# A change to a kernel

A Trainium2 kernel in raw Bass. Each change is traced through the code before it is run; then its result is given, and at the end why.

## The inputs

From the reference program:

~~~python
D_MODEL = 1024
BATCH = 1
SEQ = 512
DEPTH = 1
CHUNK = 64
EPS = 1e-6
A_HEADS = 8
A_HEAD_DIM = 64
A_WIDTH = A_HEADS * A_HEAD_DIM
A_LEFT_CHUNKS = 8
A_MAX_REL = 128
B_HEADS = 8
B_KEY_DIM = 64
B_VAL_DIM = 64
B_KWIDTH = B_HEADS * B_KEY_DIM
B_VWIDTH = B_HEADS * B_VAL_DIM
C_HEADS = 8
C_Q_RANK = 256
C_KV_RANK = 128
C_NOPE = 64
C_ROPE = 32
C_V = 64
C_WIDTH = C_HEADS * C_V
C_QBLOCK = 128
ROPE_BASE = 10000.0
N_BRANCH = 3
BRANCH_WIDTH = 512
D_FF = 4 * D_MODEL
IN_SPLIT_SIZES = (A_WIDTH, A_WIDTH, A_WIDTH,
                  B_KWIDTH, B_KWIDTH, B_VWIDTH, B_VWIDTH,
                  C_Q_RANK, C_KV_RANK, C_ROPE,
                  N_BRANCH * D_MODEL)
IN_COLS = sum(IN_SPLIT_SIZES)
DEPTH_2 = 2
HEAD_DIM = 64
N_FOX_HEADS = D_MODEL // (2 * HEAD_DIM)
N_RET_HEADS = D_MODEL // (2 * HEAD_DIM)
FOX_WIDTH = N_FOX_HEADS * HEAD_DIM
RET_WIDTH = N_RET_HEADS * HEAD_DIM
MIX_WIDTH = FOX_WIDTH + RET_WIDTH
D_FF_2 = -(-8 * D_MODEL // (3 * 128)) * 128
CONV_WIDTH = 3
def setup_inputs(seed=0):
    out = dict(first_inputs(seed))
    for name, value in second_inputs(seed + 1).items():
        if name != "x":
            out[name + "_2"] = value
    return out
def setup_inputs(seed=0):
    import zlib
    import numpy as np
    out = dict(_drawn_inputs(seed))
    spreads = {}
    factors = {'rel_bias': 8.766,
     'mla_q_norm_g': 7.885,
     'mla_kv_norm_g': 6.112,
     'forget_bias_2': 25.696,
     'conv_b_2': 8.0,
     'ple_norm_w_2': 5.489,
     'hgrn_norm_g': 6.527}
    for name, (base, spread) in spreads.items():
        noise = np.random.default_rng([zlib.crc32(name.encode()), seed]).standard_normal(out[name].shape)
        drawn = base * np.exp(spread * noise) if base else spread * noise
        out[name] = __import__('jax').numpy.asarray(drawn.astype(out[name].dtype))
    for name, factor in factors.items():
        out[name] = (out[name] * factor).astype(out[name].dtype)
    return out
~~~

## The kernel

This version passes the check below. Parts that the changes do not touch are left out, as marked.

~~~python
import numpy as np
import concourse.bass as bass
from concourse import mybir
F32 = mybir.dt.float32
F32R = mybir.dt.float32r
U32 = mybir.dt.uint32
I32 = mybir.dt.int32
ALU = mybir.AluOpType
ACT = mybir.ActivationFunctionType
AX = mybir.AxisListType
P = 128
T = 512
D = 1024
KD = D // P
# ... lines 15 to 21 left out
LAYERS = 2
# ... lines 23 to 39 left out
N_PANELS = N_BLOCK1 + LAYERS * PER_LAYER
# ... lines 41 to 45 left out
for _name, _n in [("one", 1), ("eps", 1), ("gn_eps", 1), ("inv_freq", 1), ("mix_g", KD), ("ffn_g", KD), ("q_g", 2), ("kv_g", 1),
                  ("hgrn_g", 1), ("lb", PAIRS), ("mid_g", KD), ("final_g", KD), ("mid_attn", KD), ("attn_w", LAYERS * KD), ("ffn_w", LAYERS * KD),
                  ("ple_w", LAYERS * KD), ("f_bias", LAYERS), ("conv_b", LAYERS * FT2), ("conv_w", LAYERS * FT2 * 3)]:
# ... lines 49 to 51 left out
def build(nc, dram, out):
# ... lines 53 to 72 left out
    probs = sb("probs", [P, 2, T])
# ... lines 74 to 139 left out
    def attn_tiles(l):
        return (y_hi, y_lo, 4) if l else (act_hi, act_lo, 0)
# ... lines 142 to 147 left out
    def S(name, start=0):
# ... lines 149 to 181 left out
    with block as blk:
        @blk.sync
        def _(sp):
# ... lines 185 to 224 left out
            for l in range(LAYERS):
# ... lines 226 to 235 left out
        def _(pe):
# ... lines 237 to 585 left out
            for l in range(LAYERS):
                layer = l * PER_LAYER
                attn_in, attn_base = attn_tiles(l)[0:2], attn_tiles(l)[2]
# ... lines 589 to 691 left out
        def _(act):
# ... lines 693 to 742 left out
            def norm_tile(r, k, odd, gains, i0=0, dst=(act_hi, act_lo, 0)):
                norm_high(r, k, gains, i0, dst)
                norm_square(r, k, odd)
# ... lines 746 to 960 left out
            split_ahead(0, 0, N_O, 8, lambda k, odd: norm_tile(1, k, odd, "ffn_g"))
            three_more(0, 0, N_FF)
            norm_factor(1)
            def hidden_chunk(i, last, skip=0):
# ... lines 965 to 973 left out
                split_ahead(i * 8, i * 16, N_FF + 8, 8, lambda k, odd: norm_tile(2, k, odd, "mid_attn") if last else None)
# ... lines 975 to 981 left out
            for l in range(LAYERS):
# ... lines 983 to 1009 left out
                                act.dma_start(swapped[l][j][to:to + HD // 2, :], wab[at:at + HD // 2, p + (r_query, r_key)[j], :]
                                              ).then_inc(S(f"r_swap{j}"), 16)
                    def weights(qt):
                        if qt < 4:
                            high(half + p * 2, full + p * 4, N_BLOCK1 + O_R + LOOK + qt)
                    softmax_pair(pair + 8, weights, gates_r, -1.0)
                for p in range(PAIRS):
                    pair_f(p)
                act.wait_ge(gemm_done, full + panel_done(N_BLOCK1 + O_O - 1))
                for p in range(1, PAIRS):
                    act.dma_start(decay_tile[p][:, :, :], dram["decay"][p]).then_inc(S(f"decay_loaded{p}"), 16)
                for j in range(2):
                    high(half, full, N_BLOCK1 + O_O + LOOK + j)
                for p in range(PAIRS):
                    in_place(ACT.Silu, "r_g", "r_gsilu", l * 4 + p, wb[:, p + 4, :])
                ln_exp_table()
                for p in range(PAIRS):
                    act.wait_ge(S("r_pv"), l * 4 + (p + 1))
                    nc.scalar.copy(wa[:, p, :], ret_out[p % 2][:, :])
                    nc.scalar.activation(square_r(p), ret_out[p % 2][:, :], ACT.Square).then_inc(S("r_sq"), 1)
                for p in range(PAIRS):
                    act.wait_ge(S("r_var"), l * 4 + (p + 1))
                    factor(square_r(p), ret_bank[p], 1.0, "gn_eps").then_inc(S("r_rstd"), 1)
                for j in range(KD):
                    if j < KD - 2:
                        high(half, full, N_BLOCK1 + O_O + LOOK + 2 + j)
                    norm_tile(l * 3 + 3, j, j % 2, "ffn_w", l * KD)
                three_more(half, full, N_BLOCK1 + O_FFN[0])
                norm_factor(l * 3 + 3)
                act.dma_start(wv[:, 0:2, :], dram["p"][l]).then_inc(S("e_loaded"), 16)
                done = 0
                for ch, count in enumerate(CHUNKS2):
                    first = N_BLOCK1 + O_FFN[ch]
                    def two_tiles(i, skip=0):
                        for j in range(4):
                            if j >= skip:
                                high(half + i * 2, full + i * 4, first + LOOK + j)
                            if j % 2:
                                act.wait_ge(S("h_conv"), l * FT2 + i * 2 + (done + j // 2 + 1))
                                nc.scalar.activation(probs_t[:, 1, :], probs_t[:, 0, :],
                                                     ACT.Gelu).then_inc(S("h_gelu"), 1)
                                high_of_tile("h", l * FT2 + i * 2 + (done + j // 2), y_hi[:, i * 2 + j // 2, :],
                                             probs[:, 0, :])
                    if ch == 0:
                        two_tiles(0, 3)
                    with act.Fori(1 if ch == 0 else 0, count // 2) as i:
                        two_tiles(i)
                    if ch == 2:
                        ln_exp_table()
                    split_ahead(half, full, first + 2 * count, 8, None if ch < 2 else
                                lambda k, odd: norm_tile(l * 3 + 4, k, odd, "ple_w", l * KD))
                    if ch == 0:
                        act.wait_ge(S("e_loaded"), l * 16 + 16)
                        for k in range(2):
                            nc.scalar.copy(y_hi[:, 8 + k, :], wv[:, k, :]).then_inc(S("e_hi"), 1)
                    done += count
                for m in range(KD):
                    if m % 3 == 0:
                        high(half, full, N_BLOCK1 + O_PLE + LOOK + m // 3)
                    if m in (2, 5, 7):
                        act.wait_ge(gemm_done, full + panel_done(N_BLOCK1 + O_PLE + m // 3))
                    else:
                        act.wait_ge(S("e_done"), l * 5 + (1, 2, 0, 3, 4, 0, 5)[m])
                    settle(act)
                    nc.scalar.copy(wa[:, m, :], acc[:, ple_bank[m], :]).then_inc(S("e_free"), 1)
                    if m == 6:
                        act.drain().then_inc(acc_free, 2)
                act.drain().then_inc(acc_free, 1)
                three_more(half, full, N_BLOCK1 + O_GATE)
                norm_factor(l * 3 + 4)
                def last_norm(j):
                    act.wait_ge(S("norm_x"), 8 * KD - KD + j + 1)
                    settle(act)
                    if j < 6:
                        nc.scalar.activation(wb[:, j, :], x[:, j, :], ACT.Copy, scale=par("final_g", j)
                                             ).then_inc(S("norm_hi"), 1)
                    if j < KD - 1:
                        act.wait_ge(S("norm_added", 2), 8 * KD + j + 1)
                    square = probs_t[:, j % 2, :] if j < 5 else last_squares[j - 5]
                    nc.scalar.activation(square, x[:, j, :], ACT.Square).then_inc(S("norm_sq"), 1)
# ... lines 1090 to 1095 stand in the diff
                    if j == KD - 2 and l + 1 < LAYERS:
# ... lines 1097 to 1103 stand in the diff
                        high(half, full, N_BLOCK1 + PER_LAYER + LOOK + j)
                    norm_factor(l * 3 + 5)
                else:
                    last_norm(KD - 1)
            act.wait_ge(S("norm_sum"), 9)
            nc.scalar.activation(rstd[:, :], sc[:, 0, :], ACT.Ln, bias=par("eps"), scale=1.0 / D)
            act.drain()
            nc.scalar.activation(last_rstd, rstd[:, :], ACT.Exp, scale=-0.5).then_inc(S("norm_rstd"), 1)
            nc.scalar.activation(rstd[:, :], rstd[:, :], ACT.Exp, scale=-0.5).then_inc(S("last_rstd"), 1)
            for ready, i, k in (("out_ready", 2, 3), ("out_ready", 4, 5), ("out_ready_too", 2, 1), ("out_ready", 6, 7)):
                act.wait_ge(S(ready), i)
                act.dma_start(out[k * P:(k + 1) * P, :], wb[:, k, :]).then_inc(S("out_stored"), 16)
            act.wait_ge(S("out_stored"), 16 * KD)
        @blk.vector
        def _(dve):
            v = nc.vector
            dve.wait_ge(started, 1)
            def each(layer, first, count, body):
                fours = count // 4 if count >= 8 else 0
                if fours:
                    with dve.Fori(0, fours) as i:
                        for j in range(4):
                            body(layer + i * 4 + (first + j), (first + j) % 4, i * 4 + j)
                for j in range(4 * fours, count):
                    body(layer + (first + j), (first + j) % 4, j)
            def evacuate(layer, first, count, dst_of, signal=None):
                def one(n, slot, i):
                    dve.wait_ge(gemm_done, panel_done(n))
                    v.tensor_tensor(dst_of(i), acc[:, slot, :], rstd[:, :], ALU.mult).then_inc(acc_free, 1)
                    if signal:
                        dve.drain().then_inc(S(signal), 1)
                each(layer, first, count, one)
            def add_to_x(layer, first, normed=None):
                def one(n, slot, i):
                    dve.wait_ge(gemm_done, panel_done(n))
                    v.tensor_tensor(x[:, i, :], x[:, i, :], acc[:, slot, :], ALU.add).then_inc(acc_free, 1)
                    if normed:
                        dve.drain().then_inc(S("norm_x"), 1)
                        norm_tile(normed[0], i, slot % 2 ^ first % 2, *normed[1:])
                if normed:
                    norm_start(normed[0] == 2)
                each(layer, first, 8, one)
                if normed:
                    norm_end()
            def low_of_tile(name, k, src, hi, lo):
                dve.wait_ge(S(name + "_hi"), k + 1)
                v.tensor_tensor(lo, src, hi, ALU.subtract).then_inc(S(name + "_split"), 1)
                dve.drain()
            def norm_start(both=False):
                v.memset(probs[:, 0:2 if both else 1, :], 0.0)
                dve.drain()
            def norm_low(r, k, gains, i0=0, dst=(act_hi, act_lo, 0)):
                dve.wait_ge(S("norm_hi"), r * 8 + k + 1)
                hi, lo = (half[:, dst[2] + k, :] for half in dst[0:2])
                v.scalar_tensor_tensor(lo, x[:, k, :], par(gains, i0 + k), hi,
                                       ALU.mult, ALU.subtract).then_inc(S("norm_split"), 1)
            def norm_add(r, k, odd):
                dve.wait_ge(S("norm_sq"), r * 8 + k + 1)
                last = v.tensor_tensor(probs[:, 0, :], probs[:, 0, :], probs_t[:, odd, :], ALU.add)
                if r == 2:
                    last = v.tensor_tensor(probs[:, 1, :], probs[:, 1, :], mid_squares[odd], ALU.add)
                last.then_inc(S("norm_added", 2), 1)
            def norm_tile(r, k, odd, gains, i0=0, dst=(act_hi, act_lo, 0)):
                if gains:
                    norm_low(r, k, gains, i0, dst)
                norm_add(r, k, odd)
            def norm_end():
                dve.drain().then_inc(S("norm_total"), 1)
            def split_here(src, tile, done):
                v.tensor_copy(y_hi[:, tile, :], src)
                dve.drain()
                v.tensor_tensor(y_lo[:, tile, :], src, y_hi[:, tile, :], ALU.subtract).then_inc(S(done), 1)
            def copy_values(name, pair, bank):
                dve.wait_ge(S(name + "_vt"), pair + 1)
                v.tensor_copy(vcur[:, :, :], bank.rearrange("p (t f) -> p t f", f=P)).then_inc(S(name + "_v"), 1)
            def guest(n, slot, dst, signal=None):
                dve.wait_ge(gemm_done, panel_done(n))
                v.tensor_tensor(dst, acc[:, slot, :], rstd[:, :], ALU.mult).then_inc(acc_free, 1)
                dve.drain()
                if signal:
# ... lines 1184 to 1241 left out
            for k in range(KD):
# ... lines 1243 to 1246 left out
                norm_low(0, k, "mix_g")
            for k in range(KD):
                norm_add(0, k, k % 2)
# ... lines 1250 to 1253 left out
            gains = [params[:, PARAMS[name][0]:PARAMS[name][0] + KD] for name in ("mid_attn", "mid_g", "attn_w")]
# ... lines 1255 to 1355 left out
            def pair_b(p, last):
# ... lines 1357 to 1362 left out
                def collect(n):
# ... lines 1364 to 1368 left out
                    elif h < P:
                        mask = masks[:, n - 3, :].bitcast(U32).rearrange("p (o b h) -> p o b h", o=1, h=h)
                    for hh in range(2):
# ... lines 1372 to 1374 left out
                        elif h == 256:
                            last = v.tensor_copy(s_256[:, hh, :, :], bank.rearrange("p (i q) -> p i q", i=2))
                        elif h == P:
# ... lines 1378 to 1538 left out
            for l in range(LAYERS):
# ... lines 1540 to 1622 left out
                for p in range(PAIRS):
                    pair_f(p)
                def decayed(p):
                    pair = l * 4 + p
                    dve.wait_ge(S("r_vt"), pair + 1)
                    heads = value_bank.rearrange("p (h f) -> p h f", f=HD)
                    v.tensor_reduce(head_sums[:, :, 0], heads, AX.X, ALU.add, negate=True)
                    dve.drain()
                    v.scalar_tensor_tensor(v_ret[p % 2].rearrange("p t (h f) -> p (t h) f", f=HD),
                                           head_sums[:, :, :].broadcast_to([P, 2 * TT, HD]), 1.0 / HD, heads,
                                           ALU.mult, ALU.add).then_inc(S("r_v"), 1)
                    dve.wait_ge(S(f"decay_loaded{p}"), l * 16 + 16)
                    for u in range(8):
                        jt, hh = divmod(u, 2)
                        w = T - jt * P
                        dve.wait_ge(S("r_s"), pair * 8 + (u + 1))
                        v.tensor_tensor(s_ret[p % 2][hh][:, s_off[jt]:s_off[jt] + w], lev_bank[u % 4][:, 0:w],
                                        decay_tile[p][:, hh, 0:w], ALU.mult).then_inc(S("r_sfree", 4), 1)
                    dve.drain().then_inc(S("r_st", 1), 1)
                for p in range(PAIRS):
                    decayed(p)
                dve.wait_ge(S("r_gsilu"), l * 4 + 4)
                for p in range(PAIRS):
                    dve.wait_ge(S("r_sq"), l * 4 + (p + 1))
                    v.tensor_tensor(wb[:, p + 4, :], wb[:, p + 4, :], wa[:, p, :], ALU.mult)
                dve.drain()
                for p in range(PAIRS):
                    o = wa[:, p, :]
                    dve.wait_ge(S("r_rstd"), l * 4 + (p + 1))
                    v.tensor_tensor(o, wb[:, p + 4, :], square_r(p), ALU.mult)
                    dve.drain()
                    split_here(o, p + 4, "r_y")
                    dve.drain()
                add_to_x(layer, N_BLOCK1 + O_O, (l * 3 + 3, "ffn_w", l * KD))
                dve.wait_ge(S("norm_rstd"), l * 3 + 4)
                settle(dve)
                v.memset(padded[:, 0:2], 0.0)
                done = 0
                for ch, tiles in enumerate(CHUNKS2):
                    first = N_BLOCK1 + O_FFN[ch]
                    with dve.Fori(0, tiles // 2) as i:
                        for j in range(2):
                            n = layer + i * 4 + (first + 2 * j)
                            slot = (first + 2 * j) % 4
                            tile = l * FT2 + i * 2 + (done + j)
                            y_tile = i * 2 + j
                            conv = probs_t[:, 0, :]
                            dve.wait_ge(gemm_done, panel_done(n))
                            v.tensor_tensor(padded[:, 2:T + 2], acc[:, slot, :], rstd[:, :], ALU.mult).then_inc(acc_free, 1)
                            dve.drain()
                            v.tensor_scalar(conv, padded[:, 0:T], par("conv_w", tile * 3), par("conv_b", tile),
                                            ALU.mult, ALU.add)
                            dve.drain()
                            v.scalar_tensor_tensor(conv, padded[:, 1:T + 1], par("conv_w", tile * 3 + 1), conv,
                                                   ALU.mult, ALU.add)
                            dve.drain()
                            v.scalar_tensor_tensor(conv, padded[:, 2:T + 2], par("conv_w", tile * 3 + 2), conv,
                                                   ALU.mult, ALU.add).then_inc(S("h_conv"), 1)
                            dve.wait_ge(S("h_gelu"), tile + 1)
                            v.tensor_tensor(probs_t[:, 1, :], probs_t[:, 1, :], rstd[:, :], ALU.mult)
                            dve.drain()
                            dve.wait_ge(gemm_done, panel_done(n + 1))
                            v.tensor_tensor(probs[:, 0, :], acc[:, (slot + 1) % 4, :], probs_t[:, 1, :],
                                            ALU.mult).then_inc(acc_free, 1)
                            dve.drain().then_inc(S("h_h"), 1)
                            low_of_tile("h", tile, probs[:, 0, :], y_hi[:, y_tile, :], y_lo[:, y_tile, :])
                    add_to_x(layer, first + 2 * tiles, (l * 3 + 4, "ple_w", l * KD) if ch == 2 else None)
                    if ch == 0:
                        for k in range(2):
                            dve.wait_ge(S("e_hi"), l * 2 + (k + 1))
                            v.tensor_tensor(y_lo[:, 8 + k, :], wv[:, k, :], y_hi[:, 8 + k, :],
                                            ALU.subtract).then_inc(S("e_split"), 1)
                    done += tiles
                dve.wait_ge(S("norm_rstd"), l * 3 + 5)
                settle(dve)
                dve.wait_ge(S("e_free"), l * 8 + 8)
                settle(dve)
                norm_start()
                def gate_panel(j):
                    guest(layer + (N_BLOCK1 + O_GATE + j), (O_GATE + j) % 4, wb[:, j, :], "e_g")
# ... lines 1703 to 1720 stand in the diff
                        norm_add(8, j - 1, (j - 1) % 2)
                if l + 1 < LAYERS:
                    norm_end()
            dve.wait_ge(S("norm_rstd"), 9)
            for k in range(2, KD):
                if k < 6:
                    last = v.tensor_tensor(wb[:, k, :], wb[:, k, :], last_rstd, ALU.mult)
                else:
                    last = v.scalar_tensor_tensor(wb[:, k, :], x[:, k, :], par("final_g", k), last_rstd,
                                                  ALU.mult, ALU.mult)
                last.then_inc(S("out_ready"), 1)
        @blk.gpsimd
        def _(pool):
            for name, start in starts.items():
                pool.sem_inc(sems[name], start)
            pool.sem_inc(started, 1)
            def low(n, slot, width=1024, start=0, stop=None):
                pool.wait_ge(hi_done, n + 1)
                stop = stop or width
                for at in range(start, stop, 256):
                    cut = slice(at, at + 256)
                    last = nc.gpsimd.tensor_tensor(w_lo[:, slot, cut], raw[:, slot % 2, cut], w_hi[:, slot, cut],
                                                   ALU.subtract)
                if stop == width:
                    last.then_inc(lo_done, 1)
                return last
            def lows(first, count, widths=(1024,) * 4):
                with pool.Fori(0, count // 4) as i:
                    for j in range(4):
                        low(i * 4 + (first + j), (first + j) % 4, widths[(first + j) % 4])
                for n in range(first + count // 4 * 4, first + count):
                    low(n, n % 4, widths[n % 4])
            def forget_low(n):
                slot = n % 4
                high = w_hi[:, slot, :].rearrange("p (k m) -> p k m", m=P)[:, :, FL_LOW:FL_LOW + HEADS]
                full = raw[:, slot % 2, :].rearrange("p (k m) -> p k m", m=P)[:, :, FL_LOW:FL_LOW + HEADS]
                pool.wait_ge(hi_done, n + 1)
                nc.gpsimd.tensor_tensor(high, full, high, ALU.subtract).then_inc(lo_done, 1)
            pool.wait_ge(S("first_lo"), 2)
            pool.nop().then_inc(lo_done, 1)
            low(1, 1, 1024, 0, 512).then_inc(S("second_lo"), 1)
            low(1, 1, 1024, 512)
            for n in range(2, 4):
                low(n, n % 4)
            lows(4, N_MA + LOOK - 4)
            LOW_PARTS = {3: (0, 512, 0, 256), 4: (0, 512, 256, 512), 5: (1, 512, 0, 256), 6: (1, 512, 256, 512),
                         7: (2, 1024, 0, 512), 8: (2, 1024, 512, 1024), 9: (3, 1024, 0, 512)}
            for p in range(PAIRS):
                pool.wait_ge(S("b_cum_wide"), p + 1)
                for n in range(1, n_levels):
                    if n == 3:
                        pool.wait_ge(S("b_cum"), p + 1)
                    h = LEVELS[n]
                    cum = cums[:, {256: 2, 128: 1}.get(h, 0), :]
                    cum_key = key_256[:, :] if h >= P else qcur[:, 0, :]
                    (e0, e1), (c0, c1), k0 = halves(exponent_tile(n), h), halves(cum, h), halves(cum_key, h)[0]
                    mid = c0[:, :, h - 1:h].broadcast_to([P, T // (2 * h), h])
                    pool.wait_ge(S("b_x", 1), p * 9 + (max(n - 2, 0) + 1))
                    settle(pool)
                    nc.gpsimd.tensor_tensor(e0, mid, k0, ALU.subtract)
                    if h < HD:
                        nc.gpsimd.tensor_tensor(e1, c1, mid, ALU.subtract)
                    pool.drain().then_inc(S("b_d"), 1)
                    for part in {4: (3, 4), 6: (5, 6), 9: (7, 8, 9)}.get(n, ()):
                        j, width, start, stop = LOW_PARTS[part]
                        m = p * 4 + N_MA + LOOK + j
                        low(m, m % 4, width, start, stop)
                    if n < 3 and p:
                        m = p * 4 + N_MA + LOOK - 1
                        low(m, m % 4, 1024, 256 + n * 256, 512 + n * 256)
            m = N_C + LOOK - 1
            low(m, m % 4, 1024, 512)
            for n in range(N_C + LOOK, N_MB):
                low(n, n % 4, 1024 if n <= N_UP else 512)
            lows(N_MB, N_O - N_MB, (1024, 1024, 512, 512))
            lows(N_O, N_BLOCK1 - N_O)
            for l in range(LAYERS):
                forget_low(N_BLOCK1 + l * PER_LAYER)
                lows(N_BLOCK1 + l * PER_LAYER + 1, PER_LAYER - 1)
            pool.wait_ge(S("last_rstd"), 1)
# ... lines 1801 to 1848 left out
def lay_out(a):
# ... lines 1850 to 1869 left out
    for l in range(LAYERS):
# ... lines 1871 to 1899 left out
    arrays["p"] = f(a["p_2"])[:, 0].transpose(0, 2, 1).reshape(LAYERS, 2, P, T).transpose(0, 2, 1, 3)
    arrays["positions"] = f(a["positions"])[0]
    one = np.ones((P, 1), np.float32)
    bias8 = np.zeros((P, LAYERS), np.float32)
    bias8[:HEADS] = f(a["forget_bias_2"]).T
    conv_w = f(a["conv_w_2"]).reshape(LAYERS, 3, FT2, P).transpose(3, 0, 2, 1).reshape(P, -1)
    parts = {"one": one, "eps": one * np.float32(EPS), "gn_eps": one * np.float32(GN_EPS), "inv_freq": inv_freq,
# ... lines 1907 to 1909 left out
             "mid_g": columns(f(a["final_norm_g"])), "final_g": columns(f(a["final_norm_w_2"])), "mid_attn": np.zeros((P, KD), np.float32), "attn_w": columns(f(a["attn_norm_w_2"])),
# ... lines 1911 to 1928 left out
~~~

## The check

Each version is built for the chip and then run in the instruction-level simulator with its race detector on. The run must end, and the outputs must be finite and agree with the reference within bounds. A version can fail by a data race, a semaphore race, a deadlock, NaN or inf, wrong values, a read of memory that it has not written, or a refusal by the build. The simulator fills memory that was never written with NaN and refuses most reads of bytes that still belong to an earlier tile.

## Change 1, to the kernel above

~~~diff
--- before.py
+++ after.py
@@ -1090,6 +1090,8 @@
                 for j in range(KD):
                     if 0 < j < KD - 2 and (l + 1 < LAYERS or LOOK + 2 + j < KD):
                         high(half, full, N_BLOCK1 + O_GATE + LOOK + 2 + j)
+                    if l + 1 == LAYERS and j == KD - 1:
+                        last_norm(j - 1)
                     in_place(ACT.Sigmoid, "e_g", "e_gate", l * 8 + j, wb[:, j, :])
                     if j == KD - 1:
                         ln_exp_table()
@@ -1097,7 +1099,7 @@
                         high(half, full, N_BLOCK1 + PER_LAYER + LOOK)
                     if l + 1 < LAYERS:
                         norm_tile(l * 3 + 5, j, j % 2, "attn_w", l * KD + KD, attn_tiles(l + 1))
-                    elif j:
+                    elif 0 < j < KD - 1:
                         last_norm(j - 1)
                 if l + 1 < LAYERS:
                     for j in range(1, 3):
@@ -1703,18 +1705,20 @@
                 gate_panel(0)
                 for j in range(KD):
                     gate = wb[:, j, :]
-                    if l + 1 == LAYERS and j == KD - 2:
-                        gate_panel(j + 1)
                     dve.wait_ge(S("e_gate"), l * 8 + (j + 1))
                     settle(dve)
                     v.tensor_tensor(gate, gate, wa[:, j, :], ALU.mult)
                     dve.drain()
                     v.tensor_tensor(x[:, j, :], x[:, j, :], gate, ALU.add)
                     dve.drain().then_inc(S("norm_x"), 1)
-                    if j < KD - 2:
+                    if j < KD - 2 or l + 1 == LAYERS and j == KD - 2:
                         gate_panel(j + 1)
                     if l + 1 < LAYERS:
-                        norm_tile(l * 3 + 5, j, j % 2, "attn_w", l * KD + KD, attn_tiles(l + 1))
+                        if j == KD - 1:
+                            norm_add(l * 3 + 5, j - 1, (j - 1) % 2)
+                        norm_low(l * 3 + 5, j, "attn_w", l * KD + KD, attn_tiles(l + 1))
+                        if j != KD - 2:
+                            norm_add(l * 3 + 5, j, j % 2)
                         if j == KD - 2:
                             gate_panel(j + 1)
                     elif 0 < j < 6:
~~~

### Trace

1. Hunks in order.
 - ScalarE, gate loop: in the last layer at j = 7, `last_norm(j - 1)` runs before `in_place(ACT.Sigmoid, "e_g", "e_gate", ...)`. It touches `x[:, 6, :]`, `last_squares[1]`, `norm_x`, `norm_added` and `norm_sq`.
 - ScalarE, same loop: `elif j` becomes `elif 0 < j < KD - 1`, so j = 7 no longer calls `last_norm(6)` after the sigmoid.
 - VectorE, last layer: `gate_panel(7)` moves from the head of j = 6 to just after that trip's `norm_x` increment. It touches one `acc` slot, `acc_free`, `wb[:, 7, :]` and `e_g`.
 - VectorE, layer 0: `norm_tile` is split into `norm_low` and `norm_add`. `norm_add(6)` moves from j = 6 to j = 7, after `norm_x` and before `norm_low(7)`. It touches `probs[:, 0, :]`, `probs_t[:, 0, :]` and `norm_added`.

2. Call counts. In the last layer, ScalarE runs `last_norm(0..5)` at j = 1..6, `last_norm(6)` at the head of j = 7, and `last_norm(7)` in the `else` after the loop. That is eight calls in the old order. VectorE calls `gate_panel(0)` before the loop, panels 1..6 at j = 0..5, and panel 7 at j = 6. In layer 0 the condition `j < KD - 2 or l + 1 == LAYERS and j == KD - 2` is false at j = 6, and the later `if j == KD - 2: gate_panel(j + 1)` supplies panel 7. Each panel is evacuated exactly once. Layer 0's adds are 0..5, then 6 and 7 at j = 7: eight in all, in ascending order, so `norm_added` and its thresholds keep their totals.

3. Can the last layer deadlock? Taking `e_g` and `e_gate` as counts after layer 0's 8:
 - First trips: `gate_panel(0)` raises `e_g`, sigmoid 0 raises `e_gate`, VectorE j = 0 updates x, raises `norm_x` to 57 and evacuates panel 1. ScalarE j = 1 does sigmoid 1, then `last_norm(0)`, which waits `norm_x` 57.
 - Trip 5: VectorE evacuates panel 6, then runs `norm_add(8, 4)`, which waits for the square of tile 4. ScalarE makes it in `last_norm(4)` after sigmoid 5, waiting `norm_x` 61, raised at VectorE j = 4.
 - Trip 6: sigmoid 6 needs panel 6, evacuated at VectorE j = 5. `last_norm(5)` needs `norm_x` 62 and `norm_added` 70. With a start of 2, 70 means 68 adds, which are 64 plus tiles 0..3. All are present.
 - Trip 7: `last_norm(6)` needs `norm_x` 8·8 − 8 + 7 = 63 and `norm_added` 71, meaning adds through tile 4. VectorE j = 6 needs only sigmoid 6, so it reaches 63. It then runs `gate_panel(7)` without waiting on ScalarE. Sigmoid 7 follows, VectorE j = 7 raises 64, and `last_norm(7)` needs 64 and 72.
 `last_norm(7)` needs 70 adds, that is tiles 0..5 of round 8 if VectorE alone counted them, yet VectorE's printed branch `elif 0 < j < 6` adds only 0..4. The code guards that wait with `if j < KD - 1`, so at j = 7 it is skipped. The chain has no cycle.

4. Can layer 0 deadlock? At j = 6 VectorE waits for sigmoid 6, updates x, raises `norm_x`, then `norm_low(6)` waits for `norm_hi`. ScalarE at j = 6 has done sigmoid 6 and enters `norm_tile(6)`, which provides it. VectorE then evacuates panel 7 without waiting for square 6. ScalarE's square 6 reuses `probs_t[:, 0, :]`, last read by add 4, done at VectorE j = 4. Sigmoid 7 then sees `e_g` and VectorE j = 7 proceeds. `norm_add(6)` waits for square 6, which ScalarE issued before sigmoid 7. Square 7 reuses slot 1, whose reader is add 5, done at j = 5. If `norm_square` uses the two-behind threshold that `last_norm` prints, it needs nothing deferred. The waits are satisfiable.

5. Is square 6 overwritten before its delayed add? The alternation is j % 2: square 7 goes to slot 1, and the next writer of slot 0 belongs to a later phase. ScalarE reaches that only after `norm_factor(l * 3 + 5)`, and the sum for that round follows `norm_end()`, which drains after both adds. No early overwrite appears.

6. Accumulation hazard. New VectorE order at j = 7: `norm_add(6)`, `norm_low(7)`, `norm_add(7)`. Both adds read and write `probs[:, 0, :]` and no drain stands between. Previously `gate_panel(7)` and the x updates put drains there. Does the read of add 7 see add 6? The Trainium skill's VectorE page warns that its drain does not make a same-engine read-after-write safe, and reports that a semaphore or one intervening VectorE operation removed the stale read in its measurement. Here `norm_low(7)` is such an operation, a full 512-column fp32 pass, and add 7 also waits on `norm_sq`. Square 7's printed-style wait covers add 5, not add 6, so that semaphore alone does not order the pair. Round 0 runs `for k in range(KD): norm_add(0, k, k % 2)`, the same accumulator pair with no drain and not even an intervening operation, under the same check. That shows the detector's treatment of this pattern, though not a general ordering rule; some doubt stays here.

7. Other operands at that point: `norm_add(6)` follows `dve.drain().then_inc(S("norm_x"), 1)`, so x 7 is settled before `norm_low(7)` reads it. `norm_low(7)` writes the low half of tile 7 while add 6 touches only `probs` and `probs_t`: disjoint names.

8. Early write of `last_squares[1]`. Formerly `last_norm(6)` followed sigmoid 7, hence followed `gemm_done` of panel 7. Now `norm_x` 63 can arrive while TensorE is still computing panel 7. Does `last_squares[1]` share bytes with something panel 7 still reads? Its definition is left out. `last_squares[0]` was already written after only panel 6's evacuation was guaranteed, which shows that at least that neighbour is free then; it proves nothing about element 1. No printed line makes an overlap.

9. The gate bytes: `wb[:, 7, :]` is written by `gate_panel(7)`, drained before `e_g`, read by sigmoid 7, then by VectorE after `e_gate`. `last_norm(6)` has j = 6, so it skips the `wb` write. The `rstd` that panel 7 multiplies by is rewritten only after `norm_sum` 9, which needs tile 7's square and therefore panel 7. The later evacuation delays `acc_free`, but its count and order do not change. `ln_exp_table()` still follows sigmoid 7 and precedes the final `Ln` and `Exp`; the moved operation is only a `Square`.

10. Weighing: counts and wait chains hold, and values are the same sums in the same order. The riskiest new access is the undrained add 6 to add 7 pair on `probs[:, 0, :]`, answered by the `norm_low(7)` between them and by the round 0 loop that the check accepts. The second is a hidden alias of `last_squares[1]`, which would be a data race but rests on an unseen line. The forecast is that the version passes.

Verdict before the run: it passes the check (chance of passing: 77 in 100).

### Result

The version failed with a data race.

~~~text
RaceCondition: Single-core race (core 0)
READ(probs) without proper synchronization with prior op WRITE(probs) which is DVE instruction #1335, but this READ is only synchronized with DVE instructions through #1334.
Prior Instruction I-16179 : DVE TensorTensor wait:S[norm_sq]>=47 out=[dt.float32@probs_set:[[1024, 128], [1, 512]]] in=[dt.float32@probs_set:[[1024, 128], [1, 512]], dt.float32@probs_t_set:[[1024, 128], [1, 512]]] op=AluOpType.add  update:S[norm_added]++1
Current Instruction I-16183 : DVE TensorTensor wait:S[norm_sq]>=48 out=[dt.float32@probs_set:[[1024, 128], [1, 512]]] in=[dt.float32@probs_set:[[1024, 128], [1, 512]], dt.float32@probs_t_set+512:[[1024, 128], [1, 512]]] op=AluOpType.add  update:S[norm_added]++1
~~~

## Why change 1 failed

Another version passed the same check. Against the failing version:

~~~diff
--- before.py
+++ after.py
@@ -1716,6 +1716,7 @@
                     if l + 1 < LAYERS:
                         if j == KD - 1:
                             norm_add(l * 3 + 5, j - 1, (j - 1) % 2)
+                            dve.drain()
                         norm_low(l * 3 + 5, j, "attn_w", l * KD + KD, attn_tiles(l + 1))
                         if j != KD - 2:
                             norm_add(l * 3 + 5, j, j % 2)
~~~

In the layer that has a next one, the trip j = 7 now runs `norm_add(l * 3 + 5, j - 1, (j - 1) % 2)`, then `norm_low`, then `norm_add` for tile 7. With l = 0 the round is 5, so the waits are 5·8 + 7 = 47 and 48, the two in the message. Both adds read and write `probs[:, 0, :]`.

I-16179 is DVE #1335. I-16183 is ordered only through #1334. `norm_low` does not drain, and tile 7's square need not wait for add 6, so `norm_sq` 48 does not cover it.

In the passing kernel add 6 ran at j = 6. The drain inside `gate_panel(7)` and two more in trip 7 followed it. The repair's added `dve.drain()` restores that order in the code; it does not merely hide the pair.

The deciding rule, from the message and the repair, is that this checker wants a same-engine read of a just-written result ordered by a drain or a semaphore chain. The Trainium skill's VectorE page says pipeline flushing alone is not enough, but reports that one intervening VectorE operation removed the stale read; `norm_low` is one. A chip would therefore likely be unharmed (not run), and there page and checker differ.

The trace in hindsight. Step 6 found the exact pair and then closed it. It wrote that `norm_low(7)` "is such an operation" and leaned on round 0's `for k in range(KD): norm_add(0, k, k % 2)`. It assumed that an operation which removes a stale read on silicon also counts as ordering for the race detector, and that round 0 is the same case. What orders round 0 is not printed, so it could not stand in for an ordering line here. Step 6's "with no drain and not even an intervening operation" went beyond the print, since lines 1250 to 1253, right after that `norm_add` call, are left out.

The printed code showed the gap: every printed caller but round 0, that is `add_to_x` and the gate loop before the change, has a `dve.drain()` between successive adds, and step 6 itself noted that the old drains had gone and that `norm_sq` does not order the pair. Step 10 repeated the closure as its main reason. The semaphore counts in steps 2 and 3 recount correctly, except that step 3 first says `last_norm(7)` needs `norm_added` 72; the guard `if j < KD - 1` skips that wait, as the same step then notes. Step 8's alias of `last_squares[1]` was not reported, and the passing version keeps that move.

To carry over. When a read-modify-write on VectorE moves next to another on the same buffer, list the drains it leaves behind and require a drain or a semaphore wait that covers the earlier write. An unrelated operation between them may spare the chip, yet it did not satisfy this race detector.
